# A change to a kernel

A Trainium2 kernel in raw Bass. Each change is traced through the code before it is run; then its result is given, and at the end why.

## The inputs

From the reference program:

~~~python
D_MODEL = 1024
BATCH = 1
SEQ = 512
DEPTH = 2
CTX_LEN = 256
GRID_W = 64
Q_BLOCK = 128
ROPE_THETA = 10000.0
EPS = 1e-6
F_GROUPS = 4
F_GROUP_DIM = 128
F_WIDTH = F_GROUPS * F_GROUP_DIM
MLA_HEADS = 8
MLA_Q_RANK = 256
MLA_KV_RANK = 256
MLA_NOPE_DIM = 64
MLA_ROPE_DIM = 32
MLA_QK_DIM = MLA_NOPE_DIM + MLA_ROPE_DIM
MLA_V_DIM = 64
MLA_WIDTH = MLA_HEADS * MLA_V_DIM
GQA_HEADS = 8
GQA_KV_HEADS = 2
GQA_GROUP = GQA_HEADS // GQA_KV_HEADS
GQA_HEAD_DIM = 64
GQA_WIDTH = GQA_HEADS * GQA_HEAD_DIM
GQA_KV_WIDTH = GQA_KV_HEADS * GQA_HEAD_DIM
N_BRANCHES = 3
D_FF = 4 * D_MODEL
N_MOD = 6
KV_COLS = MLA_KV_RANK + MLA_ROPE_DIM + 2 * GQA_KV_WIDTH
KV_SPLITS = (MLA_KV_RANK, MLA_KV_RANK + MLA_ROPE_DIM, MLA_KV_RANK + MLA_ROPE_DIM + GQA_KV_WIDTH)
REST_SPLITS = (F_WIDTH, F_WIDTH + MLA_Q_RANK, F_WIDTH + MLA_Q_RANK + GQA_WIDTH)
IN_COLS = KV_COLS + F_WIDTH + MLA_Q_RANK + GQA_WIDTH + N_BRANCHES * D_MODEL
HEAD_DIM = 64
N_A_LAYERS = DEPTH // 2
MEM_HEADS = 4
def setup_inputs(seed=0):
    out = dict(first_inputs(seed))
    for name, value in second_inputs(seed + 1).items():
        if name != "x":
            out[name + "_2"] = value
    return out
def setup_inputs(seed=0):
    import zlib
    import numpy as np
    out = dict(_drawn_inputs(seed))
    spreads = {}
    factors = {'ctx': 7.273,
     'b_ada': 4.072,
     'b_gate': 8.0,
     'mla_q_g': 8.0,
     'mla_kv_g': 8.0,
     'w_uq': 6.29,
     'w_uk': 6.879,
     'gqa_q_g': 8.0,
     'gqa_k_g': 8.0,
     'a_norm_2': 3.991,
     'a_q_norm_2': 8.0,
     'a_k_norm_2': 7.757,
     'a_lambda_q1_2': 3.689,
     'a_subln_2': 7.095,
     'kv_norm_2': 8.0,
     'b_norm_2': 8.0,
     'mem_norm_2': 8.0,
     'mem_q_norm_2': 8.0,
     'mem_k_norm_2': 8.0}
    for name, (base, spread) in spreads.items():
        noise = np.random.default_rng([zlib.crc32(name.encode()), seed]).standard_normal(out[name].shape)
        drawn = base * np.exp(spread * noise) if base else spread * noise
        out[name] = __import__('jax').numpy.asarray(drawn.astype(out[name].dtype))
    for name, factor in factors.items():
        out[name] = (out[name] * factor).astype(out[name].dtype)
    return out
~~~

## The kernel

This version passes the check below. Parts that the changes do not touch are left out, as marked.

~~~python
from collections import namedtuple
from contextlib import ExitStack, contextmanager
import itertools
from math import sqrt
import numpy as np
import concourse.bass as bass
from concourse import mybir
F32 = mybir.dt.float32
F32R = mybir.dt.float32r
I32 = mybir.dt.int32
ALU = mybir.AluOpType
ACT = mybir.ActivationFunctionType
AX_X = mybir.AxisListType.X
ds = bass.ds
P = 128
D = 1024
KD = D // P
S, M = 512, 256
T = S + M
XT, CT, NT = S // P, M // P, T // P
DEPTH = 2
EPS = 1e-6
H = 8
NOPE, ROT, QK = 64, 32, 96
HD = 64
KVH = 2
# ... lines 27 to 30 left out
GATE_COL = QG_COL + 512
# ... lines 32 to 35 left out
HEADS = 2 * H
SLOTS = 2
SLOT = 36 * P
# ... lines 39 to 42 left out
MEM_H = 4
# ... lines 44 to 52 left out
        self.sem, self.n = sem, 0
class Chain:
    def __init__(self, sem):
        self.sem, self.base, self.k = sem, 0, 0
# ... lines 57 to 73 left out
def bc(ap, axis, n):
    v = ap.unsqueeze(axis)
    shape = list(v.shape)
    shape[axis] = n
    return v.to_broadcast(shape)
def build(nc, A, out):
    ctx = ExitStack()
    with ctx:
        def sb(name, *shape, dt=F32):
            return ctx.enter_context(nc.sbuf_tensor(name, [P, *shape], dt))
        places = {}
# ... lines 85 to 87 left out
        def rounded_view(name, within, at, *shape):
            return nc.alloc_sbuf_tensor_at(name, [P, *shape], F32R, offset=places[within] + 4 * at)
        def signal(name):
            return Signal(ctx.enter_context(nc.semaphore(name)))
# ... lines 92 to 96 left out
        X = placed("X", NT, D)
        HT = placed("HT", KD, T)
        ring = [placed(f"ring{s}", SLOT) for s in range(SLOTS)]
        U = placed("U", 34128)
        ident = sb("ident", P)
        rope = sb("rope", XT, 96)
        modc = sb("modc", DEPTH, 6 * KD, 2)
        bgate = sb("bgate", 2, 3 * KD)
        gcol = sb("gcol", 4)
        grow = sb("grow", 2, HD)
        stat = sb("stat", 448)
        cst = sb("cst", 4)
        pick = sb("pick", 2, 2)
        def view(at, *shape):
            n = int(np.prod(shape))
            v = U[:, at:at + n]
            if len(shape) == 2:
                return v.rearrange("p (a b) -> p a b", b=shape[1])
            if len(shape) == 3:
                return v.rearrange("p (a b c) -> p a b c", b=shape[1], c=shape[2])
            return v
        P1 = view(0, NT, GATE_COL)
        O = view(0, NT, D)
        MIX = view(0, KD, T)
        at_ot = NT * GATE_COL
        OT = view(at_ot, KD, T)
# ... lines 123 to 129 stand in the diff
        G_ROWS = view(at_ft + 2 * D, 2, D)
        at_xn = at_ft + 4 * D
        XN = view(at_xn, D)
        XN_SPARE = view(at_ft, D)
        ps = ctx.enter_context(nc.psum_tensor("ps", [P, 8, 512], F32))
        x_d = nc.dram_tensor("x_scratch", (P, XT, D), F32).ap()
        hi_d = nc.dram_tensor("hi_scratch", (P, KD, T), F32).ap()
        mod_d = nc.dram_tensor("mod_scratch", (DEPTH, 2, 6 * D), F32).ap()
        LO = [rounded_view(f"w_lo{s}", f"ring{s}", 0, SLOT) for s in range(SLOTS)]
        HT_LO = rounded_view("ht_lo", "HT", 0, KD, T)
        ring_full = [signal(f"ring_full{s}") for s in range(SLOTS)]
        mm_done = signal("mm_done")
        evac_done = signal("evac_done")
# ... lines 143 to 158 left out
        hi_stored = signal("hi_stored")
# ... lines 160 to 199 left out
        o_taken = signal("o_taken")
        ones_ready = signal("ones_ready")
# ... lines 202 to 207 stand in the diff
        mac_loaded = [signal(f"mac_loaded{i}") for i in range(2)]
        mac_freed = signal("mac_freed")
# ... lines 210 to 216 left out
        credited = [mm_done, evac_done, act_done, dve_done, xn_ready, scores_ready, o_done]
        dve_chain = Chain(ctx.enter_context(nc.semaphore("dve_chain")))
        act_chain = Chain(ctx.enter_context(nc.semaphore("act_chain")))
        streams = []
        def stream(n, parts, issue):
# ... lines 222 to 224 left out
        def slot(s, k, n, at=0):
            return ring[s][:, at:at + k * n].rearrange("p (k n) -> p k n", n=n)
        def columns(w, k, width, base=0):
            def issue(sp, s, load):
                return [sp.dma_start(slot(s, k, width), rows(w, k)[:, :, ds(load * width + base, width)])]
            return issue
        def parts(hi_l, lo_l, hi_r, lo_r):
            return [(hi_l, hi_r), (hi_l, lo_r), (lo_l, hi_r)]
# ... lines 233 to 235 left out
                def _(act):
                    for k in range(KD):
                        act.activation(hi[:, k, 0:n], src[:, k, 0:n], ACT.Copy).then_inc(act_done.sem, 1)
                @b.vector
                def _(dve):
                    for k in range(KD):
                        dve.wait_ge(act_done.sem, act_done.n + k + 1)
                        last = dve.tensor_tensor(lo[:, k, 0:n], src[:, k, 0:n], hi[:, k, 0:n].bitcast(F32), ALU.subtract)
                    dve_chain.link(dve, last)
# ... lines 245 to 249 left out
        at_stream = [0]
        def first_loads(sp, wait):
            if at_stream[0] < len(streams):
                _, _, issue = streams[at_stream[0]]
                for s in range(SLOTS):
                    wait(s)
                    for d in issue(sp, s, s):
                        d.then_inc(ring_full[s].sem, 16)
        def gemm(G, mms, evac, depth, split=None, join=True, ready=None, loads=None, macs=None, behind=None, between=None, pieced=None, given=False, beside=None, middle=None):
            n, parts, issue = streams[at_stream[0]]
            at_stream[0] += 1
            with block(join) as b:
                @b.sync
                def _(sp):
                    for i in range(n // 2 - 1):
                        for s in range(SLOTS):
                            if macs:
                                macs.sp(sp, i * 2 + s)
                            sp.wait_ge(mm_done.sem, i * (2 * G) + mm_done.n + (s + 1) * G)
                            for d in issue(sp, s, i * 2 + s + 2):
                                d.then_inc(ring_full[s].sem, 16)
                    def free(s, then=None):
# ... lines 272 to 275 left out
                        sp.wait_ge(mm_done.sem, mm_done.n + (n - 1 + s) * G)
# ... lines 277 to 281 left out
                def _(pe):
                    def body(i):
                        for s in range(SLOTS):
                            pe.wait_ge(ring_full[s].sem, i * (16 * parts) + ring_full[s].n + 16 * parts)
                            for g in range(G):
# ... lines 287 to 307 left out
                                last.then_inc(mm_done.sem, 1)
                    loop(n, body)
                evac(b, n)
                if split:
                    name, cols, hi, pieces, *more = split
                    scale = more[0] if more else (None, None)
                    cols = cols if isinstance(cols, tuple) else (cols, cols)
                    def splitter(eng):
                        def body(i):
                            for s in range(SLOTS):
# ... lines 318 to 321 left out
                                one = cst[:, 1:2].to_broadcast([P, cols[s] // pieces])
# ... lines 323 to 377 left out
                    sp.dma_start(rope[:, :, :], A["rope"].rearrange("(t p) c -> p t c", p=P)).then_inc(loaded.sem, 16)
                @b.scalar
                def _(act):
                    cc = stat[:, 0:16].rearrange("p (k c) -> p k c", c=2)
                    with nc.allow_non_contiguous_dma("columns of the conditionings"):
                        act.dma_start(cc[:, :, 0:1], A["c"].rearrange("a (k p) -> p k a", p=P)).then_inc(c_loaded.sem, 16)
                        act.dma_start(cc[:, :, 1:2], A["c_ctx"].rearrange("(k p a) -> p k a", p=P, a=1)).then_inc(c_loaded.sem, 16)
                    act.wait_ge(c_loaded.sem, 32)
                    act.activation(stat[:, 16:32], stat[:, 0:16], ACT.Silu).then_inc(sil_ready.sem, 1)
                @b.gpsimd
                def _(pool):
                    for sg in credited:
                        pool.sem_inc(sg.sem, CREDIT)
                @b.vector
                def _(dve):
                    dve.memset(cst[:, 0:1], EPS)
                    dve.memset(cst[:, 1:2], 1.0)
                    for i in range(2):
                        for j in range(2):
                            dve.memset(pick[:, i, j:j + 1], 1.0 if i == j else 0.0)
# ... lines 398 to 403 left out
                def _(pe):
                    pe.wait_ge(bias_loaded.sem, 48)
                    for l in range(DEPTH):
                        last = pe.transpose(ps[:, 7, l * 6 * KD:(l + 1) * 6 * KD], BIAS[0:6 * KD, l, :],
                                            ident[0:6 * KD, 0:6 * KD])
                    last.then_inc(bias_turned.sem, 1)
                @b.vector
                def _(dve):
                    dve.wait_ge(bias_turned.sem, 1)
                    turned = ps[:, 7, 0:DEPTH * 6 * KD].rearrange("p (l j) -> p l j", l=DEPTH)
                    for c in range(2):
                        for part in range(6):
                            js = slice(part * KD, (part + 1) * KD)
                            last = dve.tensor_scalar(modc[:, :, js, c], turned[:, :, js], float(part % 3 == 1), None, ALU.add)
                    dve_chain.link(dve, last)
# ... lines 419 to 439 left out
                def _(dve):
                    dve.wait_ge(mod_turned.sem, 1)
                    m = modc[:, 0, 0:2 * KD, :]
                    dve.tensor_tensor(m, m, ps[:, 7, 0:4 * KD].rearrange("p (a b) -> p a b", b=2),
                                      ALU.add).then_inc(mod_ready.sem, 1)
# ... lines 445 to 447 left out
        class Macs:
            done = 0
# ... lines 450 to 493 left out
            def pieces(self, dve, slot_index, q0, q1):
# ... lines 495 to 547 left out
                def _(sp):
                    with nc.allow_non_contiguous_dma("columns of small parameters"):
                        for part in range(2):
                            sp.dma_start(bgate[:, part, :], A["b_gate"][l].rearrange("(j p) -> p j", p=P)).then_inc(loaded.sem, 16)
                        sp.dma_start(gcol[:, 0:2], A["mla_kv_g"][l].rearrange("(j p) -> p j", p=P)).then_inc(loaded.sem, 16)
                        sp.dma_start(gcol[:, 2:4], A["mla_q_g"][l].rearrange("(j p) -> p j", p=P)).then_inc(loaded.sem, 16)
                    sp.dma_start(grow[:, 0, :], A["gqa_q_g"][l].partition_broadcast(P)).then_inc(loaded.sem, 16)
                    sp.dma_start(grow[:, 1, :], A["gqa_k_g"][l].partition_broadcast(P)).then_inc(loaded.sem, 16)
                    sp.wait_ge(loaded.sem, loaded.n + 96)
# ... lines 557 to 615 left out
        def place_tile(act, p, l, part, t, bank, n=KD):
            who = 0 if t < XT else 1
            tokens = slice(t * P, (t + 1) * P)
# ... lines 619 to 624 left out
        def round_tile(act, p, t, n=None):
            tokens = slice(t * P, (t + 1) * P)
            act.wait_ge(turn_taken.sem, p.taken + (t if n is None else n) + 1)
            act.activation(HT_HI[:, :, tokens], HT[:, :, tokens], ACT.Copy).then_inc(hi_ready.sem, 1)
        def place_in_halves(act, p, l, part, t, bank):
            who = 0 if t < XT else 1
            tokens = slice(t * P, (t + 1) * P)
# ... lines 632 to 645 left out
        def rest_in_halves(dve, p, l, t):
            tokens = slice(t * P, (t + 1) * P)
            for half in range(2):
# ... lines 649 to 654 left out
                rest = dve.tensor_tensor(HT_LO[:, ks, tokens], HT[:, ks, tokens], HT_HI[:, ks, tokens].bitcast(F32),
                                         ALU.subtract)
                rest.then_inc((ht_ready if half else late_lo).sem, 1)
        def gain_tile(act, p, n, t, bank):
            tokens = slice(t * P, (t + 1) * P)
# ... lines 660 to 664 left out
        def rest_tile(pool, p, t, n=None):
            tokens = slice(t * P, (t + 1) * P)
# ... lines 667 to 676 left out
        def first_ht():
            p = tile_pass(NT, NT)
            ada_biases()
            with block(False) as b:
                @b.vector
                def _(dve):
                    for t in range(NT):
                        if t == 0:
                            dve.wait_ge(x_loaded.sem, 16)
                        if t == XT:
                            dve.wait_ge(ctx_loaded.sem, 16)
                        spread(dve, p, t, EPS, t)
                        dve.tensor_scalar(XNS[:, t, :], X[:, t, :], MV[:, t, 0:1], RSTD[:, t:t + 1],
                                          ALU.subtract, ALU.mult).then_inc(xn_ready.sem, 1)
                @b.scalar
                def _(act):
# ... lines 693 to 696 left out
                    for t in range(NT):
# ... lines 698 to 700 left out
                        if t == 4:
                            act.wait_ge(ring_full[0].sem, 16)
# ... lines 703 to 707 left out
                def _(pool):
                    for q in range(4):
                        pool.wait_ge(w_rounded[0].sem, q + 1)
                        pool.tensor_tensor(LO[0][:, first_piece(q)], ring[0][:, first_piece(q)],
                                           PROJECT_W[0][:, first_piece(q)].bitcast(F32), ALU.subtract).then_inc(w_split[0].sem, 1)
# ... lines 713 to 716 left out
                def _(sp):
                    store_hi(sp, p)
                @b.scalar
                def _(act):
                    act.wait_ge(mod_ready.sem, 1)
                    for t in range(NT):
                        place_tile(act, p, 0, 0, t, 2 * (t % 2), HALF)
                        act.wait_ge(half_placed.sem, t + 1)
                        round_tile(act, p, t)
                @b.gpsimd
                def _(pool):
                    for t in range(NT):
                        rest_tile(pool, p, t)
# ... lines 730 to 732 left out
        def place_half(dve, p, t):
            who = 0 if t < XT else 1
            tokens = slice(t * P, (t + 1) * P)
# ... lines 736 to 749 left out
        def project(nt, width, col, dst, join=True, ready=None, macs=None, given=False, beside=None, more=False):
            def mms(s, g, d):
                tokens = slice(g * P, (g + 1) * P)
                return [(4 + d, width, [p for k in range(KD) for p in parts(HT_HI[:, k, tokens], HT_LO[:, k, tokens],
                                                                           *weight_parts(s, PROJECT_W, width, k, 0, width))])]
            def evac(b, n):
                @b.scalar
                def _(act):
                    def body(i):
                        for s in range(2):
                            for g in range(nt):
                                d = s * nt + g
                                act.wait_ge(mm_done.sem, i * (2 * nt) + mm_done.n + d + 1)
                                act.activation(dst[:, g, ds(i * (2 * width) + col + s * width, width)],
                                               ps[:, 4 + d % 4, 0:width], ACT.Copy).then_inc(evac_done.sem, 1)
                    loop(n, body)
# ... lines 766 to 779 left out
        def fourier(nt):
            groups = [(0, XT, S, 1, f) for f in range(4)] + [(XT, CT, M, S // M, f) for f in range(4) if nt > XT]
# ... lines 782 to 787 left out
            with block(False) as b:
                @b.tensor
                def _(pe):
                    def sums(i):
                        t0, n, toks, step, f = groups[i]
                        for trig in range(2):
# ... lines 794 to 800 left out
                            last.then_inc(mm_done.sem, 1)
                    def transform(i):
                        toks = groups[i][2]
# ... lines 804 to 807 left out
                        last.then_inc(mm_done.sem, 1)
                    pe.wait_ge(dft_loaded.sem, dft_loaded.n)
                    pe.wait_ge(evac_done.sem, evac_done.n)
                    for i in range(N + 1):
                        if i < N:
                            sums(i)
# ... lines 814 to 819 stand in the diff
                        t0, n, toks, step, f = groups[i]
                        half = toks // 2
                        for trig in range(2):
                            src, to = ps[:, 2 * (i % 2) + trig], AB[i % 2][:, trig]
                            act.wait_ge(mm_done.sem, mm_done.n + sums_at(i, trig))
# ... lines 825 to 827 left out
                    def transform(i):
                        t0, n, toks, step, f = groups[i]
                        act.wait_ge(mm_done.sem, mm_done.n + transform_at(i))
# ... lines 831 to 843 left out
                            transform(i - 1)
            act_done.n += 1
# ... lines 846 to 851 stand in the diff
        def squares(dve, src, sums, width):
            shape = list(src.shape)[1:]
# ... lines 854 to 859 left out
        def turn(dve, src, first, second, cos, sin, tmps, done=None):
# ... lines 861 to 867 left out
            if done:
                last.then_inc(done.sem, 1)
            else:
                dve_chain.link(dve, last)
        def tmp4(*shape, places=None):
# ... lines 873 to 882 left out
        def grouped(nt, nq):
            return (P1[:, 0:nt, KG_COL:VG_COL].rearrange("p t (h d) -> p t h d", d=HD),
                    P1[:, 0:nq, QG_COL:GATE_COL].rearrange("p t (h d) -> p t h d", d=HD),
                    RS[:, 12:12 + 2 * nt].rearrange("p (a b) -> p a b", b=2),
                    RS[:, 24:24 + 8 * nq].rearrange("p (a b) -> p a b", b=8))
        def prepare_vector(b, nt, nq):
            kg, qg, kg_sums, qg_sums = grouped(nt, nq)
# ... lines 890 to 893 left out
            def _(dve):
# ... lines 895 to 901 left out
                dve.tensor_tensor(cq, cq, bc(RS[:, 6:6 + nq], 2, 256), ALU.mult).then_inc(latents_scaled.sem, 1)
                dve.tensor_tensor(ckv, ckv, bc(RS[:, 0:nt], 2, 256), ALU.mult).then_inc(latents_scaled.sem, 1)
                kr = P1[:, 0:XT, KR_COL:KR_COL + ROT]
                turn(dve, kr, kr[:, :, 0:16], kr[:, :, 16:32], rope[:, :, 0:16], rope[:, :, 16:32], tmp4(XT, 16), kr_turned)
        def grouped_heads(dve, nt, nq):
            kg, qg, kg_sums, qg_sums = grouped(nt, nq)
            spare = X[:, :, :].rearrange("p t d -> p (t d)")
            places = [spare[:, at:at + S] for at in (0, S, 4 * T, 4 * T + S)]
            dve.tensor_tensor(kg, kg, bc(kg_sums, 3, HD), ALU.mult)
            dve_chain.link(dve, dve.tensor_tensor(qg, qg, bc(qg_sums, 3, HD), ALU.mult))
# ... lines 912 to 924 stand in the diff
                jobs.append(([P1[:, t, col:col + P] for t in range(n)], j, n * P))
            with block(False) as b:
                @b.tensor
                def _(pe):
                    for n, (srcs, _, _) in enumerate(jobs):
                        pe.wait_ge(latents_scaled.sem, latents_scaled.n + 1 + n // 2)
                        pe.wait_ge(evac_done.sem, evac_done.n + n - 3)
                        for i, src in enumerate(srcs):
                            last = pe.transpose(ps[:, LATENT_BANKS[n] + i // 4, (i % 4) * P:(i % 4 + 1) * P], src, ident[:, :])
# ... lines 934 to 944 stand in the diff
        LATENT_BANKS = (6, 0, 2, 4)
        at_kf = at_att
# ... lines 947 to 974 stand in the diff
                    for g, (pairs, cols, dst, gain) in enumerate(groups):
                        act.wait_ge(mm_done.sem, mm_done.n + g + 1)
                        if g == 2 * nq:
                            act.wait_ge(kr_turned.sem, kr_turned.n)
                        src = ps[:, g % 8, 0:cols]
# ... lines 980 to 984 left out
                def _(sp):
                    sp.wait_ge(mm_done.sem, mm_done.n + len(groups))
                    for d in streams[at_stream[0]][2](sp, 0, 0):
# ... lines 988 to 1001 stand in the diff
                        dve.wait_ge(evac_done.sem, evac_done.n + 2 * t + 4)
                        two = qm[:, t:t + 2]
                        turn(dve, two, two[:, :, :, 64:80], two[:, :, :, 80:96], bc(rope[:, t:t + 2, 0:16], 2, H),
                             bc(rope[:, t:t + 2, 16:32], 2, H),
                             [view(at_pr + i * 256, 2, H, 16) for i in range(4)], q_turned if t == XT - 2 else None)
                @b.gpsimd
                def _(pool):
                    kr = P1[:, 0:nt, KR_COL:KR_COL + ROT]
                    pool.wait_ge(kr_turned.sem, kr_turned.n)
                    for h in range(H):
                        last = pool.tensor_copy(KF[:, 0:nt, h, NOPE:QK], kr)
                    last.then_inc(ones_ready.sem, 1)
# ... lines 1014 to 1020 stand in the diff
        PART = KD * 96
        homes = [("X", 0), ("X", 4 * T), ("U", at_ft + 4 * T)]
        QH, QL, KH, KL = [[rounded_view(f"{name}{i}", where, at + n * T, T) for i, (where, at) in enumerate(homes)]
                          for n, name in enumerate(("q_hi", "q_lo", "k_hi", "k_lo"))]
        VA = [rounded_view(f"v_hi{p}", "ring1", 1536 + p * 1536, NT, P) for p in range(2)]
        VB = [rounded_view(f"v_lo{p}", "ring1", 1536 + p * 1536 + 768, NT, P) for p in range(2)]
        PB = 4
        PH = [rounded_view(f"p_hi{i}", "U", at_pr + i * 512, 512) for i in range(PB)]
        PF = [ring[1][:, i * 512:(i + 1) * 512] for i in range(PB - 1)] + [view(at_pr + PB * 512, 512)]
        PL = [rounded_view(f"p_lo{i}", "ring1", i * 512, 512) for i in range(PB - 1)] + [
            rounded_view(f"p_lo{PB - 1}", "U", at_pr + PB * 512, 512)]
# ... lines 1032 to 1037 left out
        def ones_row(dve, i):
            dve.tensor_scalar(KH[i][QK:QK + 1, :], cst[QK:QK + 1, 1:2].to_broadcast([1, T]), 1.0, None, ALU.mult)
# ... lines 1040 to 1044 left out
        def attend(l, nq):
# ... lines 1046 to 1056 left out
            pieces = {h: (["q", "k", "rest"] if new_keys(h) else ["q", "rest"] if ctx else ["q"]) for h in range(HEADS)}
# ... lines 1058 to 1091 left out
                return g % UH in (1, 4, UH - 1)
            def early(*kinds):
                return [t[2:] for t in times if t[0] < 0 and t[2] in kinds]
# ... lines 1095 to 1101 stand in the diff
                @b.sync
                def _(sp):
                    for h in range(HEADS):
                        past(sp, n_taken, nt_0, h + 1)
                        sp.dma_start(row(h)[:, 0:nq * P].rearrange("a (t q) -> a t q", q=P).bitcast(F32),
                                     NMT[0:nq, :].bitcast(F32)).then_inc(row_loaded.sem, 16)
                        if H < h <= H + 4:
                            past(sp, pv_done, pv_0, H * UH)
                            hi_again(sp, 2 * (h - H - 1))
                @b.tensor
# ... lines 1112 to 1117 stand in the diff
                                src = q_cols(h, t) if what == "q" else k_cols(h, t)
                                c = at + t % XT * P
                                last = pe.transpose(ps[0:QK if mla(h) else HD, 4, c:c + P], src, ident[:, :])
                        last.then_inc(j_ready.sem, 1)
                    def maximum(h, m):
# ... lines 1123 to 1127 left out
                        q, k = QH[h % HB], KH[kbuf(h)]
# ... lines 1129 to 1161 left out
                    def values(g):
# ... lines 1163 to 1169 left out
                        va, vb, hi, lo = VA[h % 2], VB[h % 2], PH[g % PB], PL[g % PB]
# ... lines 1171 to 1175 left out
                                last = pe.matmul(o, lhsT[:, t, :], rhs[:, c], start=(n == 0 and t in (0, XT) and t == (XT if j == 6 else 0)),
                                                 stop=(n == 2 and t == NT - 1))
# ... lines 1178 to 1188 stand in the diff
                        for kind, h, i in due(g, "piece", "row"):
                            piece(h, i) if kind == "piece" else maxima_turned(h)
# ... lines 1191 to 1204 left out
                def _(act):
# ... lines 1206 to 1228 left out
                    def inverse_sums(h, part):
                        r = h % 2 * HD
                        ones = slice(HD - r, P - r)
# ... lines 1232 to 1246 left out
                    for g in range(LAST + 1):
                        exponentials(g + AHEAD)
                        if g == LAST:
                            act.wait_ge(ring_full[0].sem, ring_full[0].n + 16 * 6)
                            act.wait_ge(v_split.sem, vs_0 + values_at[HEADS])
                            for q in range(2):
                                cols = slice(q * 4 * P, (q + 1) * 4 * P)
                                act.activation(gate_w[:, cols], ring[0][:, cols], ACT.Copy).then_inc(w_rounded[0].sem, 1)
# ... lines 1255 to 1257 left out
                def _(dve):
# ... lines 1259 to 1293 left out
                    def output(h, part):
                        r = h % 2 * HD
                        v, ones = slice(r, r + HD), slice(HD - r, P - r)
# ... lines 1297 to 1317 left out
                    for g in range(LAST + 1):
                        for t in due(g, "rest", "maximum", "row", "output"):
                            work(*t)
# ... lines 1321 to 1326 stand in the diff
                    def rest(g):
                        if g >= LAST:
# ... lines 1329 to 1333 left out
                        pool.tensor_tensor(PL[g % PB][:, :], PF[g % PB], PH[g % PB][:, :].bitcast(F32),
                                           ALU.subtract).then_inc(p_split.sem, 1)
                    def head_values(h, part):
# ... lines 1337 to 1340 left out
                        cols = slice(0, HD) if p == 0 else slice(HD, P)
# ... lines 1342 to 1346 left out
                        else:
                            pool.wait_ge(v_rounded.sem, vr_0 + n + 1)
                            pool.tensor_tensor(VB[p][:, :, cols], src, VA[p][:, :, cols].bitcast(F32),
                                               ALU.subtract).then_inc(v_split.sem, 1)
# ... lines 1351 to 1371 left out
            for sg in (v_rounded, v_split):
                sg.n += values_at[HEADS]
# ... lines 1374 to 1379 stand in the diff
        SIG = view(at_att + KD * T, 512), view(at_att + KD * T + 512, 256)
        at_y = KD * T + 24 * P
        Y_W = [[[rounded_view(f"y_w_hi{s}{i}_{at}", "U", at, n * P) for at, n in places] for i, places in enumerate(of)]
               for s, of in enumerate((([(at_y, 4)], [(at_y + 4 * P, 4)]),
                                       ([(at_y + 8 * P, 4)], [(at_y + 12 * P, 1), (33728, 3)])))]
        GATE_HT = rounded_view("gate_ht_hi", "U", at_att, KD, T)
# ... lines 1386 to 1395 left out
        def gates_issue(l):
            def issue(sp, s, load):
# ... lines 1398 to 1404 left out
        def gated(l, nq, macs):
# ... lines 1406 to 1418 left out
            def parts_of(s, br, what):
                cols = columns_of(br, what)
# ... lines 1421 to 1452 left out
            def evac(b, n):
                @b.scalar
                def _(act):
                    def weights(u, which):
                        act.wait_ge(ring_full[u].sem, ring_full[u].n + 16 * 6)
# ... lines 1458 to 1468 left out
                    for u in range(n):
                        for g, (br, (c0, c1)) in enumerate(order(u)):
                            act.wait_ge(mm_done.sem, mm_done.n + u * G + g + 1)
# ... lines 1472 to 1477 left out
                def _(pool):
                    one = cst[:, 1:2].to_broadcast([P, 4 * P])
                    for u in range(n):
                        s = u % 2
                        pool.wait_ge(ring_full[s].sem, ring_full[s].n + (u // 2 + 1) * 16 * 6)
# ... lines 1483 to 1559 left out
        def mix_norm(l, nq, G, macs):
# ... lines 1561 to 1569 left out
            with block(False) as b:
# ... lines 1571 to 1628 left out
                def _(act):
                    act.wait_ge(mixed.sem, mixed_now)
                    def first_weights():
                        act.wait_ge(ring_full[1].sem, ring_full[1].n + 16)
                        for q in range(W_PIECES // 2):
                            two = slice(q * 2 * WN // W_PIECES, (q + 1) * 2 * WN // W_PIECES)
# ... lines 1635 to 1687 left out
        WN = KD * CH * P
        W_PIECES = 8
# ... lines 1690 to 1768 left out
                    def _(sp):
                        sp.dma_start(x_d, X[:, 0:XT, :]).then_inc(x_stored.sem, 16)
# ... lines 1771 to 2101 left out
        def project2(tiles, width, src, dst, w_hi=None, join=True, ready=None, bank=0, behind=None, beside=None,
                     gain=None, by=("vector", "vector"), between=None, given=False):
# ... lines 2104 to 2128 left out
        def features(tiles, src, dst, func, w_hi, by="vector", beside=None, hi=None, lo=None, scale=1.0, join=True, gain=None,
                     ready=None, behind=None, bank=0, between=None, middle=None, loads=None):
# ... lines 2131 to 2147 left out
                    def _(pool):
                        for g in range(2 * tiles):
                            pool.wait_ge(evac_done.sem, evac_done.n + g + 1)
                            pool.tensor_tensor(lo[:, g, :], dst[:, g, :], hi[g][:, :].bitcast(F32), ALU.subtract)
# ... lines 2152 to 2199 left out
        def heads(x, n=None):
# ... lines 2201 to 2265 left out
                    def _(act):
                        self.round(act, 1)
                    @b.tensor
                    def _(pe):
                        self.first(pe, which)
                        banks_read(pe)
                        pe.wait_ge(w_split[1].sem, self.split[1] + KD)
                        for t in range(XT):
                            for k in self.order:
                                self.products(pe, 1, t, k)
                            if entry and t >= 2:
                                entry.turn(pe, t - 2)
# ... lines 2278 to 2303 left out
            def turn(self, pe, t):
                turn_tile(pe, self.p, t, self.source(t), self.bank(t))
# ... lines 2306 to 2401 left out
        class Sticks:
# ... lines 2403 to 2406 left out
            UP, PAIRS = 3, SB_H // 2
# ... lines 2408 to 2475 left out
            def run(self, out, gates):
                UP, PAIRS, LAST = self.UP, self.PAIRS, self.LAST
# ... lines 2478 to 2599 left out
        def softmaxes(l, qm, front, norms=None, sticks=None):
# ... lines 2601 to 2603 left out
            C = len(jobs)
# ... lines 2605 to 2770 left out
            with block(False) as b:
# ... lines 2772 to 2930 left out
                def _(dve):
# ... lines 2932 to 2996 left out
                    def value_ones():
                        for p in range(2):
                            ones = slice(HD, P) if p == 0 else slice(0, HD)
                            one = bc(cst[:, 1:2].to_broadcast([P, CT]), 2, HD)
# ... lines 3001 to 3227 left out
                def _(pool):
                    entry.scaled(pool, 0)
                    for q in range(1, 4):
                        entry.scaled(pool, q)
                        entry.weights_rest(pool, q - 1)
                    entry.rest(pool, 0)
                    entry.weights_rest(pool, 3)
                    for t in range(1, XT):
                        entry.rest(pool, t)
# ... lines 3237 to 3239 left out
                def _(act):
                    entry.place(act, XT + 1)
                @b.gpsimd
                def _(pool):
                    for t in range(XT, NT):
                        entry.rest(pool, t)
        def memory_and_queries(split_b, entry):
            def mms(s, g, d):
# ... lines 3248 to 3252 left out
                tokens = slice(g * P, (g + 1) * P)
# ... lines 3254 to 3256 left out
            def evac(b, n):
                @b.scalar
                def _(act):
                    for s in range(2):
                        for g in range(4):
                            act.wait_ge(mm_done.sem, mm_done.n + s * 4 + g + 1)
                            dst = QM2[:, g, :] if s else MK[1][:, g % 2, g // 2 * 256:g // 2 * 256 + 256]
                            act.activation(dst, ps[:, g, 0:256], ACT.Copy).then_inc(evac_done.sem, 1)
# ... lines 3265 to 3273 left out
        def gates_ahead(tiles, src, dst, w_hi, between, middle, beside, loads):
            with block(False) as b:
                @b.scalar
                def _(act):
                    act.wait_ge(ring_full[0].sem, ring_full[0].n + 16)
                    for q in range(4):
                        piece = slice(q * tiles * 2 * P, (q + 1) * tiles * 2 * P)
                        act.activation(w_hi[0][:, piece], ring[0][:, piece], ACT.Copy).then_inc(w_rounded[0].sem, 1)
# ... lines 3282 to 3304 left out
        for l in range(DEPTH):
# ... lines 3306 to 3317 left out
                early.first = -1
            fourier_loads(now)
# ... lines 3320 to 3327 stand in the diff
            mix, wo_done_at = mix_norm(l, nq, G, macs)
            now = mlp(l, nq, mix, wo_done_at)
        second_block()
def constants():
# ... lines 3332 to 3338 left out
    rope = np.concatenate([*angles(ROT), *angles(HD)], -1).astype(np.float32)
# ... lines 3340 to 3369 left out
~~~

## The check

Each version is built for the chip and then run in the instruction-level simulator with its race detector on. The run must end, and the outputs must be finite and agree with the reference within bounds. A version can fail by a data race, a semaphore race, a deadlock, NaN or inf, wrong values, a read of memory that it has not written, or a refusal by the build. The simulator fills memory that was never written with NaN and refuses most reads of bytes that still belong to an earlier tile.

## Change 1, to the kernel above

~~~diff
--- before.py
+++ after.py
@@ -123,7 +123,11 @@
         DFT = X[:, 0:XT, :].rearrange("p t (a n) -> p (t a) n", n=S)
         at_ft = at_ot + KD * T
         FT = view(at_ft, 4, T)
-        CTT = view(at_ft + 4 * T, 4, T)
+        CTT_HI = rounded_view("ctt_hi", "U", at_ot, 4, T)
+        CTT_LO = rounded_view("ctt_lo", "U", at_ft + 4 * T, 4, T)
+        at_uv = 30144 + 768 + 1024
+        UQ_HI, UK_HI = [rounded_view(n, "U", at_ot + 4 * T + at, 2, w) for n, at, w in (("uq_hi", 0, 768), ("uk_hi", 1536, 512))]
+        UV_HI = rounded_view("uv_hi", "U", at_uv, 2, 512)
         at_att = at_ft + 8 * T
         ATT = 30144 - at_att
         GB_ROWS = view(at_ft, 2, D)
@@ -202,6 +206,10 @@
         q_turned = signal("q_turned")
         latents_scaled = signal("latents_scaled")
         kr_turned = signal("kr_turned")
+        up_rounded = signal("up_rounded")
+        up_split = signal("up_split")
+        latents_split = signal("latents_split")
+        heads_turned = signal("heads_turned")
         r_ready = signal("r_ready")
         w1_free = signal("w1_free")
         p_cast = signal("p_cast")
@@ -814,6 +822,22 @@
                         if i:
                             transform(i - 1)
                 prepare_vector(b, NT, nt)
+                @b.gpsimd
+                def _(pool):
+                    one = cst[:, 1:2].to_broadcast([P, 512])
+                    pool.wait_ge(hi_stored.sem, hi_stored.n)
+                    _, parts, _ = streams[at_stream[0]]
+                    done = 0
+                    for slot_index, at, hi in ((0, 0, UQ_HI), (0, 1536, UK_HI), (1, 0, UV_HI)):
+                        pool.wait_ge(ring_full[slot_index].sem, ring_full[slot_index].n + 16 * parts)
+                        flat = hi[:, :, :].rearrange("p k n -> p (k n)")
+                        for q in range(0, flat.shape[1], 512):
+                            w = ring[slot_index][:, at + q:at + q + 512]
+                            pool.tensor_tensor(flat[:, q:q + 512], w, one, ALU.mult).then_inc(up_rounded.sem, 1)
+                            done += 1
+                            pool.wait_ge(up_rounded.sem, up_rounded.n + done)
+                            pool.tensor_tensor(LO[slot_index][:, at + q:at + q + 512], w, flat[:, q:q + 512].bitcast(F32),
+                                               ALU.subtract).then_inc(up_split.sem, 1)
                 @b.scalar
                 def _(act):
                     def sums(i):
@@ -846,6 +870,7 @@
             dve_done.n += 1
             mm_done.n += 3 * N
             evac_done.n += 3 * N
+            up_rounded.n += 7
             return mm_done.n - 3 * N + sums_at(N - 1, 1)
         RS = stat[:, 128:128 + 96]
         TMP = view(at_att, 6144)
@@ -912,13 +937,17 @@
             for n, heads, src, g in ((nt, KVH, kg, 1), (nq, H, qg, 0)):
                 gains = bc(bc(grow[:, g, :], 1, heads), 1, n)
                 dve_chain.link(dve, dve.tensor_tensor(src, src, gains, ALU.mult))
-            for heads, src in ((KVH, kg), (H, qg)):
-                for t in range(0, XT, 2):
-                    two = src[:, t:t + 2]
-                    turn(dve, src, two[:, :, :, 0:32], two[:, :, :, 32:64],
-                         bc(rope[:, t:t + 2, 32:64], 2, heads), bc(rope[:, t:t + 2, 64:96], 2, heads),
-                         tmp4(2, heads, 32, places=places))
-        def latents(nt, nq):
+            for t in range(0, XT, 2):
+                turn_heads(dve, kg, KVH, t, places)
+        def turn_heads(dve, src, heads, t, places, done=None):
+            two = src[:, t:t + 2]
+            turn(dve, src, two[:, :, :, 0:32], two[:, :, :, 32:64],
+                 bc(rope[:, t:t + 2, 32:64], 2, heads), bc(rope[:, t:t + 2, 64:96], 2, heads),
+                 tmp4(2, heads, 32, places=places), done)
+        def turn_queries(dve, nt, nq, t):
+            spare = [view(at_ot + 4096 + i * S, S) for i in range(4)]
+            turn_heads(dve, grouped(nt, nq)[1], H, t, spare, heads_turned)
+        def latents(nt, nq, sums_done):
             jobs = []
             for j in (2, 3, 0, 1):
                 n, col = (nt, j * P) if j < 2 else (nq, CQ_COL + (j - 2) * P)
@@ -934,11 +963,28 @@
                         last.then_inc(mm_done.sem, 1)
                 @b.scalar
                 def _(act):
+                    act.wait_ge(hi_stored.sem, hi_stored.n)
                     for n, (_, j, cols) in enumerate(jobs):
                         act.wait_ge(mm_done.sem, mm_done.n + n + 1)
                         src = ps[:, LATENT_BANKS[n]:LATENT_BANKS[n] + 2, :].rearrange("p a b -> p (a b)")[:, 0:cols]
-                        act.activation(CTT[:, j, 0:cols], src, ACT.Identity,
+                        act.activation(CTT_HI[:, j, 0:cols], src, ACT.Identity,
                                        scale=gcol[:, j:j + 1]).then_inc(evac_done.sem, 1)
+                @b.vector
+                def _(dve):
+                    dve.wait_ge(mm_done.sem, sums_done)
+                    for i in range(HB - 1):
+                        ones_row(dve, i)
+                    for p in range(2):
+                        ones = slice(HD, P) if p == 0 else slice(0, HD)
+                        one = bc(cst[:, 1:2].to_broadcast([P, NT]), 2, HD)
+                        dve.tensor_scalar(VA[p][:, :, ones], one, 1.0, None, ALU.mult)
+                        dve.tensor_scalar(VB[p][:, :, ones], one, 0.0, None, ALU.mult)
+                    for n, (_, j, cols) in enumerate(jobs):
+                        dve.wait_ge(evac_done.sem, evac_done.n + n + 1)
+                        src = ps[:, LATENT_BANKS[n]:LATENT_BANKS[n] + 2, :].rearrange("p a b -> p (a b)")[:, 0:cols]
+                        dve.scalar_tensor_tensor(CTT_LO[:, j, 0:cols], src, gcol[:, j:j + 1],
+                                                 CTT_HI[:, j, 0:cols].bitcast(F32), ALU.mult,
+                                                 ALU.subtract).then_inc(latents_split.sem, 1)
             latents_scaled.n += 2
             mm_done.n += len(jobs)
             evac_done.n += len(jobs)
@@ -947,28 +993,35 @@
         KF = view(at_kf, NT, H * QK).rearrange("p t (h d) -> p t h d", d=QK)
         VF = view(at_kf + NT * H * QK, NT, 512)
         at_pr = at_kf + NT * (H * QK + 512)
-        def up(nt, nq, sums_done):
-            n, parts, issue = streams[at_stream[0]]
+        def up(nt, nq):
+            _, pieces, _ = streams[at_stream[0]]
             at_stream[0] += 1
-            uq, uk = slot(0, 2, 768), slot(0, 2, 512, 1536)
+            UQ_LO = LO[0][:, 0:1536].rearrange("p (k n) -> p k n", n=768)
+            UK_LO = LO[0][:, 1536:2560].rearrange("p (k n) -> p k n", n=512)
             groups = []
             for t in range(nq):
                 for h in range(2):
-                    groups.append(([(CTT[:, 2 + k, t * P:(t + 1) * P], uq[:, k, h * 384:(h + 1) * 384]) for k in range(2)],
+                    cols, tokens = slice(h * 384, (h + 1) * 384), slice(t * P, (t + 1) * P)
+                    groups.append(([pair for k in range(2) for pair in parts(CTT_HI[:, 2 + k, tokens], CTT_LO[:, 2 + k, tokens],
+                                                                            UQ_HI[:, k, cols], UQ_LO[:, k, cols])],
                                    384, P1[:, t, F_COL + h * 384:F_COL + (h + 1) * 384], QK ** -0.5))
             for t in range(nt):
-                groups.append(([(CTT[:, k, t * P:(t + 1) * P], uk[:, k, :]) for k in range(2)], 512,
+                tokens = slice(t * P, (t + 1) * P)
+                groups.append(([pair for k in range(2) for pair in parts(CTT_HI[:, k, tokens], CTT_LO[:, k, tokens],
+                                                                        UK_HI[:, k, :], UK_LO[:, k, :])], 512,
                                KF[:, t, :, 0:NOPE], None))
             with block(False) as b:
                 @b.tensor
                 def _(pe):
-                    for s in range(2):
-                        pe.wait_ge(ring_full[s].sem, ring_full[s].n + 16 * parts)
-                    pe.wait_ge(hi_stored.sem, hi_stored.n)
                     for g, (pairs, cols, _, _) in enumerate(groups):
-                        pe.wait_ge(evac_done.sem, evac_done.n + max(g - 7, min(0, g // 2 - 2)))
+                        if g in (0, 2, 4):
+                            pe.wait_ge(latents_split.sem, latents_split.n + 2 + g // 2)
+                        if g in (0, 2 * nq):
+                            pe.wait_ge(up_split.sem, up_split.n + (5 if g else 3))
+                        if g >= 8:
+                            pe.wait_ge(evac_done.sem, evac_done.n + g - 7)
                         for k, (lhsT, rhs) in enumerate(pairs):
-                            last = pe.matmul(ps[:, g % 8, 0:cols], lhsT, rhs, start=(k == 0), stop=(k == 1))
+                            last = pe.matmul(ps[:, g % 8, 0:cols], lhsT, rhs, start=(k == 0), stop=(k == len(pairs) - 1))
                         last.then_inc(mm_done.sem, 1)
                 @b.scalar
                 def _(act):
@@ -988,14 +1041,6 @@
                         d.then_inc(ring_full[0].sem, 16)
                 @b.vector
                 def _(dve):
-                    dve.wait_ge(mm_done.sem, sums_done)
-                    for i in range(HB - 1):
-                        ones_row(dve, i)
-                    for p in range(2):
-                        ones = slice(HD, P) if p == 0 else slice(0, HD)
-                        one = bc(cst[:, 1:2].to_broadcast([P, NT]), 2, HD)
-                        dve.tensor_scalar(VA[p][:, :, ones], one, 1.0, None, ALU.mult)
-                        dve.tensor_scalar(VB[p][:, :, ones], one, 0.0, None, ALU.mult)
                     grouped_heads(dve, nt, nq)
                     qm = P1[:, 0:nq, F_COL:F_COL + 768].rearrange("p t (h d) -> p t h d", d=QK)
                     for t in range(0, XT, 2):
@@ -1014,7 +1059,9 @@
             ones_ready.n += 1
             q_turned.n += 1
             for s in range(2):
-                ring_full[s].n += 16 * parts
+                ring_full[s].n += 16 * pieces
+            up_split.n += 7
+            latents_split.n += 4
             mm_done.n += len(groups)
             evac_done.n += len(groups)
         HB = 3
@@ -1095,7 +1142,8 @@
             casts = list(itertools.accumulate([0] + [int(on_dve(g)) for g in range(LAST)]))
             prologue = early("piece", "maximum", "row")
             v_mm, v_evac = mm_done.n, evac_done.n
-            uv = slot(1, 2, 512)
+            UV_LO = LO[1][:, 0:1024].rearrange("p (k n) -> p k n", n=512)
+            turned_at = {1: 0, 4: 2}
             def value_tile(n):
                 return n - 1 if 0 <= n - 1 < NT else None
             with block(False) as b:
@@ -1112,6 +1160,8 @@
                 def _(pe):
                     def piece(h, i):
                         n = piece_at[h] + i
+                        if h == H and i == 0:
+                            pe.wait_ge(heads_turned.sem, heads_turned.n + len(turned_at))
                         past(pe, j_split, js_0, n)
                         for what, tiles, at in piece_parts(h, i):
                             for t in tiles:
@@ -1178,11 +1228,14 @@
                         last.then_inc(pv_done.sem, 1)
                     def up_values(t):
                         past(pe, evac_done, v_evac, t - 2)
-                        for k in range(2):
-                            last = pe.matmul(ps[:, 5 + t % 3, :], CTT[:, k, t * P:(t + 1) * P], uv[:, k, :], start=(k == 0),
-                                             stop=(k == 1))
+                        tokens = slice(t * P, (t + 1) * P)
+                        pairs = [pair for k in range(2) for pair in parts(CTT_HI[:, k, tokens], CTT_LO[:, k, tokens],
+                                                                          UV_HI[:, k, :], UV_LO[:, k, :])]
+                        for k, (lhsT, rhs) in enumerate(pairs):
+                            last = pe.matmul(ps[:, 5 + t % 3, :], lhsT, rhs, start=(k == 0), stop=(k == len(pairs) - 1))
                         last.then_inc(mm_done.sem, 1)
                     pe.wait_ge(evac_done.sem, v_evac)
+                    pe.wait_ge(up_split.sem, up_split.n)
                     pe.wait_ge(q_turned.sem, q_turned.n)
                     pe.wait_ge(ones_ready.sem, ones_ready.n)
                     def turns(g):
@@ -1321,6 +1374,8 @@
                         rounded(g + AHEAD - 1)
                         for t in due(g, "late rest"):
                             work(*t)
+                        if g in turned_at:
+                            turn_queries(dve, NT, nq, turned_at[g])
                     dve.wait_ge(o_taken.sem, o_0 + HEADS)
                 @b.gpsimd
                 def _(pool):
@@ -1374,6 +1429,7 @@
             for sg in (mm_done, evac_done):
                 sg.n += NT
             r_ready.n += HEADS * (1 + ctx)
+            heads_turned.n += len(turned_at)
             hi_back.n += 64
         OT_HI = rounded_view("ot_hi", "X", 0, KD, T)
         OT_LO = rounded_view("ot_lo", "U", at_ot, KD, T)
@@ -3320,8 +3376,8 @@
             project(nq, REST // 4, KV_COLS, P1, False, macs=early)
             sums_done = fourier(nq)
             kr_turned.n += 1
-            latents(NT, nq)
-            up(NT, nq, sums_done)
+            latents(NT, nq, sums_done)
+            up(NT, nq)
             attend(l, nq)
             macs = Macs([(l, part, half) for part in (2, 3, 4, 5) for half in range(2)], 1 if last else 2, 7)
             G = gated(l, nq, macs)
~~~

### Trace

1. The diff in order.
- Layout: CTT (U 20160) becomes CTT_HI at `at_ot` and CTT_LO at `at_ft + 4 * T`; UQ_HI, UK_HI and UV_HI are new views of U.
- Signals: up_rounded, up_split, latents_split, heads_turned.
- fourier: a gpsimd body rounds and splits the up weights of ring 0 and ring 1; up_rounded.n gains 7.
- grouped_heads: the queries' rotation leaves it; turn_heads and turn_queries are added, with temporaries at `at_ot + 4096`.
- latents: act waits for hi_stored; a vector body takes ones_row, the ones of VA and VB, and CTT_LO from PSUM.
- up: six products per group, waits on latents_split and up_split; ring_full and hi_stored waits and the vector prologue go.
- attend: UV_HI/UV_LO products, a wait on heads_turned, turn_queries after g = 1 and g = 4.
- Calls: sums_done moves from up to latents.

2. Addresses, in floats. GATE_COL = 544 + 512 + 256 + 512 = 1824, so at_ot = 10944; at_ft = 17088; at_att = 23232. CTT_HI is 10944-14016, UQ_HI 14016-15552, UK_HI 15552-16576, CTT_LO 20160-23232 (the old CTT bytes). KF is 23232-27840, VF 27840-30912, at_pr = 30912. UV_HI is 31936-32960. The q_m rotation temporaries `view(at_pr + i * 256, 2, H, 16)` end at 31936, exactly where UV_HI begins. All fits in 34128, and no allocation grows.

3. Does UV_HI collide with PH? PH[2] is 31936-32448 and PH[3] is 32448-32960, the same bytes. Last readers are up_values(0..5). Old and new code both read the second weight from ring 1 floats 0-1024, which are PF[0] and PF[1]. Those are written for units 0 and 1, so a schedule in which PF[0] waits for the last value tile also protects PH[2], filled two units later. The exponentials' waits are in lines left out; the overlap is no tighter than the one on ring 1.

4. Pool counts. Pieces of 512: UQ 1536 gives 3, UK 1024 gives 2, UV 1024 gives 2, total 7. `done` runs 1..7 and each subtract waits for `up_rounded.n + done`, so the read of `flat` across instructions is ordered by a semaphore. up_split reaches 3 after UQ, 5 after UK, 7 after UV. up waits for 3 at g = 0 and for 5 at g = 2 * nq (12 or 8); attend waits for up_split.n after `+= 7`. All agree. The subtract writes LO over its own input `w`, element on element. All operands are in SBUF, legal for GpSimd.

5. Can a later load satisfy the pool's ring_full wait? Slot 0 is reloaded only after `mm_done.n + len(groups)`, and those matmuls wait for up_split. Slot 1 was waited for by the pool, and its result by attend. The removed PE waits are covered through the pool.

6. Suspicion: UQ_HI is written while something still reads at_ot. The new `pool.wait_ge(hi_stored.sem, hi_stored.n)` suggests that HT_HI lies there; the line placing HT_HI is left out. The hi_stored wait covers the DMA's read. For the projection's reads, the pool's only other printed gate is ring_full[0]. The printed free(s) waits for `(n - 1 + s) * G`, so the slot 0 load may start with the last projection load still multiplying from HT_HI. If HT_HI covers 14016-16576 and nothing in lines 272-281 or in the projection's pool work adds a wait, that is a race. UV_HI needs ring_full[1], which follows n * G, and is free of it. The deciding lines are left out, so this stays the main open risk.

7. CTT_HI is written by act after latents' transposes complete. The PE executes matmuls in program order by the Trainium skill's TensorE page, so every projection read is over, and hi_stored covers the DMA. It closes.

8. latents in PSUM. Act reads banks 6-7, 0-1, 2-3, 4-5 for jobs 0..3, and the DVE reads the same pair only after `evac_done.n + n + 1`, while act has moved to another pair. up's g = 0 and 1 write banks 0 and 1 after latents_split + 2 (jobs 0 and 1 read); g = 2, 3 use banks 2, 3 after + 3; g = 4..7 use 4..7 after + 4. From g = 8 the evac_done wait `n + g - 7` frees bank g % 8: at g = 8 one evacuation, bank 0. No collision of the kind the Trainium skill's PSUM page warns about.

9. scalar_tensor_tensor has one PSUM tensor input; the other tensor and the pointer scalar are in SBUF at partition 0. This is legal. CTT_LO = src * gain - rounded(src * gain), the right remainder for jobs j = 2, 3, 0, 1. Columns beyond nq * P of the query latents are not read by up, whose t < nq.

10. Earlier ones. ones_row(0) and (1) write partition 96 of X at 1536 and 4608. DFT is X 0-4096, and the `sums_done` wait moved along. grouped_heads' spare places 0, 512, 3072, 3584 do not touch those rows. KH[2], lying inside CTT_LO, is skipped by `HB - 1`. VA and VB begin at ring 1 float 1536; weights read there by the projection precede the sums on PE.

11. turn_queries. Temporaries are 15040-17088, four of 512, matching 2 * 8 * 32. They overlap UQ_HI and UK_HI, last read by up. The DVE reaches g = 1 only after work on attend's transposes, issued behind up on PE. CTT_HI ends at 14016. OT pieces at those offsets belong to heads 10 and above, far later. Both rotations (t = 0 and 2) increment heads_turned, and PE waits for 2 at piece(H, 0). That piece serves unit H * UH, well past g = 4 unless pieces run ahead by nearly a whole half; the timetable is left out, but eight heads lie between. The keys keep their rotation in grouped_heads, ahead of q_turned.

12. Products. Each group lists hi*hi, hi*lo and lo*hi for k = 0, 1; start at k = 0, stop at `len(pairs) - 1` = 5. One bank holds 384 or 512 columns. `parts` inside up is the outer function because the stream's count is renamed `pieces`; in fourier the local `parts` shadows it only inside the pool's body. attend uses the outer one.

13. Weighing. Counts, banks, names and operand legality agree. The riskiest access is the pool's write of UQ_HI and UK_HI: ring_full[0] alone does not cover the last projection load, and the place of HT_HI and the rest of free are unseen. A data race there would be the first failure. Since no printed line puts a reader on those bytes, the printed code holds together, and the forecast is a narrow pass.

Verdict before the run: it passes the check (chance of passing: 57 in 100).

### Result

The version failed with a data race.

~~~text
RaceCondition: Single-core race (core 0)
WRITE(uq_hi_51) without proper synchronization with prior op READ(ht_hi_57) which is PE instruction #856, but this WRITE is only synchronized with PE instructions through #842.
Prior Instruction I-1612 :  PE Matmult out=[dt.float32@ps_set+3072:[[4096, 128], [1, 320]]] in=[dt.float32r@w_lo1_55_set+1280:[[4608, 128], [1, 320]], dt.float32r@ht_hi_57_set+3072:[[6144, 128], [1, 128]]] start_tensor_calc=False stop_tensor_calc=False tile_size=(128, 128) tile_position=(0, 0) 
Current Instruction I-2115 :  PL TensorTensor wait:S[ring_full0]>=80 out=[dt.float32r@uq_hi_51_set:[[1536, 128], [1, 512]]] in=[dt.float32@ring0_set:[[4608, 128], [1, 512]], dt.float32@cst_set+1:[[4, 128], [0, 512]]] op=AluOpType.mult  update:S[up_rounded]++1
~~~

## Trying a fix

Step 6 found it: `uq_hi` (U 14016) is `ht_hi` float 3072, so HT_HI starts at `at_ot`. PE #856 still reads it with `w_lo1`, while `ring_full0`>=80 orders the pool only behind #842. The pool must wait for the projection's last `mm_done`.

~~~diff
--- before.py
+++ after.py
@@ -827,4 +827,5 @@
                     one = cst[:, 1:2].to_broadcast([P, 512])
                     pool.wait_ge(hi_stored.sem, hi_stored.n)
+                    pool.wait_ge(mm_done.sem, mm_done.n)
                     _, parts, _ = streams[at_stream[0]]
                     done = 0
~~~

In fourier's block `mm_done.n` is the projection's final count, since the sums are waited for above it and the total grows only after the block. All those matmuls precede it on PE, so UQ_HI, UK_HI and UV_HI are written after their last reads. PE's sums need nothing from this pool body, so no cycle arises. The risk is a second fault the race hid, in attend's left-out timetable or the overlap of UV_HI with PH. Chance of passing: 77 in 100.

The patched version passed the check.

The run confirms that the wait on `mm_done.n` orders the Pool writes behind the projection's matmuls; the patched version was not run on a chip. The patch cures the fault. It gives up rounding and splitting slot 0's up weights while the last projection load still multiplies, which the placement of `UQ_HI` and `UK_HI` inside `HT_HI` makes unsafe.

## Why change 1 failed

The rule comes from the code's need: a write may not start before every earlier read of its bytes, by DMA and by matmul alike, is ordered ahead of it. Before the change `up` took the weights for the queries and keys straight from ring 0, and made no rounded copy of them in U. On a chip the engines run independently, so Pool can overwrite an operand that PE still needs. That is real harm, though not run.

The trace in hindsight. Step 6 traced the right path: `ring_full[0]`, `(n - 1 + s) * G`, the last load's reads of `HT_HI`. It then left the matter open, and step 13 turned it into a pass with "no printed line puts a reader on those bytes".

Taken literally, that sentence holds, because the line that places `HT_HI` is left out, but it is no ground for a pass. `project` reads `parts(HT_HI[:, k, tokens], ...)` in every load. The change puts `pool.wait_ge(hi_stored.sem, hi_stored.n)` before the first write of `UQ_HI`, and act has the same wait before `CTT_HI` at `at_ot`. A wait for the store of `HT_HI` just before these writes suggests that they reuse its bytes, and the message shows the overlap. `KD * T` = 6144 floats also fit exactly from `at_ot` 10944 to `at_ft` 17088.

With that placement the printed counts decide: slot 0's load guarantees `(n - 1) * G` matmul groups, and `n * G` are needed. Step 6 allowed for an extra wait elsewhere; the run shows that none ordered this pair. Step 7's argument for `CTT_HI` holds, because act waits for later matmuls.

To carry over. When a change writes early into a buffer that both a DMA and matmuls read, check that every reader is ordered ahead of the write, by a wait of its own or through another; here the DMA's completion and a ring load freed by slot 0's last matmuls did not cover slot 1's last matmuls.
